# A change to a kernel

A Trainium2 kernel in Tile for eight cores. Each change is traced through the code before it is run; then its result is given, and at the end why.

## The inputs

From the reference program:

~~~python
D_MODEL = 1024
BATCH = 1
SEQ = 512
DEPTH = 2
MEM_LEN = 256
D_FF = 2816
FFN_RES = 0.5
EPS = 1e-6
MIX_W = D_MODEL
CONV_W = D_MODEL // 4
CONV_LEN = 3
HG_HEAD_DIM = 64
HG_W = 3 * D_MODEL // 8
HG_HEADS = HG_W // HG_HEAD_DIM
HG_EXP_CLIP = 80.0
RW_HEAD_DIM = 64
RW_W = MIX_W - CONV_W - HG_W
RW_HEADS = RW_W // RW_HEAD_DIM
RW_DECAY_RANK = 64
RW_A_RANK = 64
RW_G_RANK = 128
RW_PROJ = 3 * RW_W + RW_DECAY_RANK + RW_A_RANK + RW_G_RANK
RW_SPLITS = (RW_W, 2 * RW_W, 3 * RW_W, 3 * RW_W + RW_DECAY_RANK, 3 * RW_W + RW_DECAY_RANK + RW_A_RANK)
RW_DECAY_SCALE = 0.606531
RW_GN_EPS = 64e-5
CONV_PROJ = 3 * CONV_W
HG_PROJ = 4 * HG_W
IN_W = CONV_PROJ + HG_PROJ + RW_PROJ
CHUNK = 64
XA_HEADS = 4
XA_HEAD_DIM = D_MODEL // XA_HEADS
kernel_name = 'hybrid_conv_hgrn2_rwkv7_macaron_memxattn'
_drawn_inputs = setup_float32
def setup_float32(seed: int = 0) -> dict:
    key = jax.random.key(0)
    ks = iter(jax.random.split(key, 40))
    nrm = lambda shape, scale: jax.random.normal(next(ks), shape, jnp.float32) * scale
    gain = lambda shape: 1.0 + nrm(shape, 0.02)
    L, D = DEPTH, D_MODEL
    return {
        'x': nrm((BATCH, SEQ, D), 1.0),
        'mem': nrm((BATCH, MEM_LEN, D), 1.0),
        'ffn1_norm': gain((L, D)),
        'ffn1_w_in': nrm((L, D, 2 * D_FF), D ** -0.5),
        'ffn1_w_out': nrm((L, D_FF, D), D_FF ** -0.5),
        'mix_norm': gain((L, D)),
        'w_mix_in': nrm((L, D, IN_W), D ** -0.5),
        'w_mix_out': nrm((L, MIX_W, D), MIX_W ** -0.5),
        'conv_w': nrm((L, CONV_LEN, CONV_W), CONV_LEN ** -0.5),
        'conv_b': nrm((L, CONV_W), 0.02),
        'hgrn_lb_logits': nrm((L, HG_W), 0.1),
        'hgrn_norm': gain((L, HG_W)),
        'rwkv_mu': jax.random.uniform(next(ks), (L, RW_PROJ), jnp.float32),
        'rwkv_w0': nrm((L, RW_W), 0.5),
        'rwkv_w2': nrm((L, RW_DECAY_RANK, RW_W), RW_DECAY_RANK ** -0.5),
        'rwkv_a0': nrm((L, RW_W), 0.1),
        'rwkv_a2': nrm((L, RW_A_RANK, RW_W), RW_A_RANK ** -0.5),
        'rwkv_g2': nrm((L, RW_G_RANK, RW_W), RW_G_RANK ** -0.5),
        'rwkv_k_k': 0.85 + nrm((L, RW_W), 0.05),
        'rwkv_k_a': 1.0 + nrm((L, RW_W), 0.05),
        'rwkv_r_k': nrm((L, RW_HEADS, RW_HEAD_DIM), 0.1),
        'rwkv_ln_w': gain((L, RW_W)),
        'rwkv_ln_b': nrm((L, RW_W), 0.02),
        'xattn_norm': gain((L, D)),
        'mem_norm': gain((L, D)),
        'xattn_wq': nrm((L, D, D), D ** -0.5),
        'xattn_wkv': nrm((L, D, 2 * D), D ** -0.5),
        'xattn_wo': nrm((L, D, D), D ** -0.5),
        'ffn2_norm': gain((L, D)),
        'ffn2_w_in': nrm((L, D, 2 * D_FF), D ** -0.5),
        'ffn2_w_out': nrm((L, D_FF, D), D_FF ** -0.5),
        'final_norm': gain((D,)),
    }
def setup_float32(seed=0):
    import zlib
    import numpy as np
    out = dict(_drawn_inputs(seed))
    spreads = {}
    factors = {'ffn1_norm': 3.542,
     'conv_b': 4.554,
     'hgrn_lb_logits': 8.0,
     'hgrn_norm': 6.198,
     'rwkv_a0': 2.974,
     'rwkv_k_k': 8.0,
     'rwkv_ln_w': 7.092,
     'rwkv_ln_b': 6.776,
     'xattn_norm': 8.0,
     'mem_norm': 8.0,
     'ffn2_norm': 5.441,
     'final_norm': 2.901}
    for name, (base, spread) in spreads.items():
        noise = np.random.default_rng([zlib.crc32(name.encode()), seed]).standard_normal(out[name].shape)
        drawn = base * np.exp(spread * noise) if base else spread * noise
        out[name] = jnp.asarray(drawn.astype(out[name].dtype))
    for name, factor in factors.items():
        out[name] = (out[name] * factor).astype(out[name].dtype)
    return out
def setup_inputs():
    return {k: jnp.asarray(v).astype(jnp.bfloat16) for k, v in setup_float32(0).items()}
~~~

## The kernel

This version passes the check below. Parts that the changes do not touch are left out, as marked.

~~~python
import numpy as np
import ml_dtypes
import concourse.bass as bass
from concourse import mybir
F32 = mybir.dt.float32
BF = mybir.dt.bfloat16
F16 = mybir.dt.float16
AF = mybir.ActivationFunctionType
OP = mybir.AluOpType
AX = mybir.AxisListType
G8 = [list(range(8))]
ALL = ("core_a", "core_b", "hbm")
D, S, T, KT, FF, FFC = 1024, 512, 64, 8, 2816, 352
TH = T + 2
DECAY = 0.606531
DEBUG = False
def input_shard_spec():
    return {
        "ffn1_w_out": (None, ALL, None),
        "ffn2_w_out": (None, ALL, None),
    }
def _constants():
    p = np.arange(128)
    t = np.arange(64)
    same = (p[:, None] // 64 == p[None, :] // 64).astype(np.float32)
    s_p, t_p = (p % 64)[:, None], t[None, :]
    def level(s, q, n):
        return ((s // (2 * n) == q // (2 * n)) & (s % (2 * n) < n) & (q % (2 * n) >= n)).astype(np.float32)
    parts = {}
    parts["ident"] = np.eye(128)
    parts["ones"] = np.ones((128, 128))
    parts["same"] = same
    parts["mean"] = same / 64.0
# ... lines 34 to 36 left out
    parts["lev1"] = -level(s_p, t_p, 1)
    parts["lev"] = np.concatenate([-level(t_p, s_p, n) for n in (2, 4, 8, 16, 32)], 1)
# ... lines 39 to 41 left out
    parts["hg"] = np.concatenate([level(s_p, t_p, n) for n in (1, 2, 4, 8, 16, 32)] + [(s_p == t_p).astype(np.float32)], 1)
    offs, cols, o = {}, [], 0
    for k, v in parts.items():
        offs[k] = (o, o + v.shape[1])
        o += v.shape[1]
        cols.append(v)
    return np.concatenate(cols, 1).astype(ml_dtypes.bfloat16), offs
def kernel(tc, ins, outs):
    nc = tc.nc
    V, A, P, PE, SY = nc.vector, nc.scalar, nc.gpsimd, nc.tensor, nc.sync
# ... lines 52 to 54 left out
def _body(tc, nc, ins, outs, es):
    V, A, P, PE, SY = nc.vector, nc.scalar, nc.gpsimd, nc.tensor, nc.sync
# ... lines 57 to 63 left out
    def sb(shape, dt=BF, name=None, tag=None, bufs=1):
        cnt[0] += 1
        n = name or f"t{cnt[0]}"
        return cur[-1].tile(list(shape), dt, name=f"{n}_{cnt[0]}", tag=tag or n, bufs=bufs)
# ... lines 68 to 70 left out
    def sw_(shape, dt=F32, name=None, r=0):
        cnt[0] += 1
        n = 4 if dt == F32 else 2
        for d in shape[1:]:
            n *= d
        t = big.tile(list(shape), dt, name=f"{name}_{cnt[0]}", offset=bo[r])
# ... lines 77 to 79 left out
    def at(shape, name, off, dt=F32):
        cnt[0] += 1
        return big.tile(list(shape), dt, name=f"{name}_{cnt[0]}", offset=off)
    def after(dma, inst):
        tc.add_manual_dep(dma.ins, inst.ins.name, mybir.DependencyInfo(mybir.DependencyClass.Sync, mybir.DependencyReason.DATA), reason="load window")
    class phase:
        def __init__(self, name, banks={"ps": 8}):
            self.cm = [tc.sbuf_pool(name=name, bufs=1, reuse_waits="tile")]
            self.keys = list(banks)
            self.cm += [tc.psum_pool(name=f"{name}_{k}", bufs=n, reuse_waits="tile") for k, n in banks.items()]
        def __enter__(self):
            ps_ = [c.__enter__() for c in self.cm]
            cur.append(ps_[0])
            psp.append(dict(zip(self.keys, ps_[1:])))
        def __exit__(self, *a):
            cur.pop()
            psp.pop()
            for c in reversed(self.cm):
                c.__exit__(*a)
    def ps(shape, dt=F32, tag="ps"):
        cnt[0] += 1
        return psp[-1][tag].tile(list(shape), dt, name=f"ps{cnt[0]}", tag=tag)
    def dbg(name, ap, dt=None):
        if DEBUG:
            d = nc.dram_tensor("dbg_" + name, list(ap.shape), ap.dtype)
            SY.dma_start(out=d[tuple(slice(None) for _ in ap.shape)], in_=ap)
    def bc(ap, axis, n):
        a = ap.unsqueeze(axis)
        shape = list(a.shape)
        shape[axis] = n
        return a.to_broadcast(shape)
    def coll(pairs):
        with tc.collective(replica_groups=G8, shared_outs=[o for o, _, _, _ in pairs], sems=len(pairs)) as cc:
            incs = []
            for (o, i, kind, pat), sem in zip(pairs, cc.sems):
                incs.append(cc.remote_dma_broadcast_einops(o, i, remote_sem=sem, **{kind: pat}))
            for (o, i, kind, pat), sem, inc in zip(pairs, cc.sems, incs):
                cc.wait_inc(sem, inc, acquire=[o])
    class Coll:
        def __init__(self, dsts, stream=None):
            self.dsts, self.incs = dsts, []
            self.cm = tc.collective(replica_groups=G8, shared_outs=dsts, sems=len(dsts), stream=stream)
            self.cc = self.cm.__enter__()
        def send(self, src, kind, pat):
            i = len(self.incs)
            self.incs.append(self.cc.remote_dma_broadcast_einops(self.dsts[i], src, remote_sem=self.cc.sems[i], **{kind: pat}))
# ... lines 126 to 134 left out
    C = sb([128, cdata.shape[1]], name="C")
    idb = sb([128, 128], name="idb")
    g1i = sb([8, 128], name="g1i")
    SY.dma_start(out=idb[:], in_=cdram[:, 0:128])
    SY.dma_start(out=g1i[:], in_=ins["ffn1_norm"][0].rearrange("(k p) -> k p", p=128))
    xf = big.tile([128, 4, D], BF, name="xf", offset=0)
    wi0 = pool.tile([128, KT, 704], BF, name="wi", tag="wi")
    swi = ins["ffn1_w_in"][0].rearrange("(k p) n -> p k n", p=128)
    for a in range(4):
        SY.dma_start(out=xf[:, :, 256 * a:256 * a + 256], in_=ins["x"][0].rearrange("(a p) n -> p a n", p=128)[:, :, 256 * a:256 * a + 256])
        for g in range(2):
            SY.dma_start(out=wi0[:, 2 * a:2 * a + 2, 352 * g:352 * g + 352], in_=swi[:, 2 * a:2 * a + 2, bass.ds(pid * FFC + FF * g, FFC)])
    cn = {k: C[:, a:b] for k, (a, b) in offs.items()}
# ... lines 148 to 150 left out
    idh = sb([128, 128], F16, name="idh")
    idh3 = sb([128, T], F16, name="idh3")[:]
# ... lines 153 to 155 left out
    def load_wi(which, l, gate=None, n=4, old=None):
        wi = old or pool.tile([128, KT, 704], BF, name="wi", tag="wi")
        src = ins[which + "_w_in"][l].rearrange("(k p) n -> p k n", p=128)
        for k in range(0, KT, n):
            for g in range(2):
                d = SY.dma_start(out=wi[:, k:k + n, 352 * g:352 * g + 352], in_=src[:, k:k + n, bass.ds(pid * FFC + FF * g, FFC)])
                if gate is not None:
                    after(d, gate)
        return wi
    def load_wo(which, l, gate=None):
        wo = pool.tile([128, 3, D], BF, name="wo", tag="wo")
        d1 = SY.dma_start(out=wo[:, 0:2, :], in_=ins[which + "_w_out"][l][0:256].rearrange("(k p) n -> p k n", p=128))
        d2 = SY.dma_start(out=wo[0:96, 2, :], in_=ins[which + "_w_out"][l][256:352])
        if gate is not None:
# ... lines 170 to 188 left out
    BDt = {}
    for n, dt in [(n, F32) for n in ("sq", "bt", "kt")] + [(n, F16) for n in ("mak", "btm", "ktm", "vp", "A1", "A2", "hv", "kx", "g0", "g1", "g2", "Z0", "Z1", "TT0", "TT1", "NT")]:
        BDt[n] = sb([128, 3, 2, T], dt, name=f"BD{n}")
    KBb = [sb([128, 7, 2, T], F16, name=f"KB{i}") for i in range(3)]
# ... lines 193 to 201 left out
    def setup_consts():
        V.tensor_copy(Cf[:], C[:, 0:704])
        V.tensor_copy(idh[:], ident)
        V.tensor_copy(idh3, cn["idp"])
    def setup_zero():
        P.memset(w2p[:], 0.0)
        P.memset(a2p[:], 0.0)
        for n, dt in [(n, F32) for n in ("sq", "bt", "kt")] + [(n, F16) for n in ("mak", "btm", "ktm", "vp", "A1", "A2", "hv", "kx", "g0", "g1", "g2", "Z0", "Z1", "TT0", "TT1", "NT")]:
            P.memset(BDt[n][:], 0.0)
        for t in KBb:
            P.memset(t[:], 0.0)
    def setup_loads():
# ... lines 214 to 217 left out
        for n in ("ffn1_norm", "mix_norm", "xattn_norm", "mem_norm", "ffn2_norm"):
            SY.dma_start(out=st1[r:r + 16, :], in_=rows(ins[n][:, :], "l (k p) -> (l k) p"))
            o1[n] = r
            r += 16
        SY.dma_start(out=st1[r:r + 8, :], in_=rows(ins["final_norm"][:], "(k p) -> k p"))
# ... lines 223 to 225 left out
        SY.dma_start(out=st2[r:r + 12, :], in_=rows(ins["conv_w"][:, :, :], "l c (j p) -> (l c j) p"))
        o2["conv_w"] = r
        r += 12
        SY.dma_start(out=st2[r:r + 4, :], in_=rows(ins["conv_b"][:, :], "l (j p) -> (l j) p"))
        o2["conv_b"] = r
        r += 4
        for n in ("hgrn_lb_logits", "hgrn_norm", "rwkv_k_k", "rwkv_k_a", "rwkv_ln_w", "rwkv_ln_b"):
            SY.dma_start(out=st2[r:r + 6, :], in_=rows(ins[n][:, :], "l (j p) -> (l j) p"))
            o2[n] = r
            r += 6
        SY.dma_start(out=st2[r:r + 6, :], in_=rows(ins["rwkv_r_k"][:, :, :].rearrange("l h d -> (l h d)"), "(j p) -> j p"))
        o2["rwkv_r_k"] = r
        r += 6
        for n in ("rwkv_w0", "rwkv_a0"):
            SY.dma_start(out=st2[r:r + 6, :], in_=rows(ins[n][:, :], "l (j p) -> (l j) p"))
            o2[n] = r
            r += 6
        for l in range(2):
            m = rows(ins["rwkv_mu"][l], "(j p) -> j p")
            o2["mu", l] = r
            SY.dma_start(out=st2[r:r + 2, :], in_=m[9:11])
            SY.dma_start(out=st2[r + 2:r + 5, :], in_=m[3:6])
            SY.dma_start(out=st2[r + 5:r + 8, :], in_=m[0:3])
            SY.dma_start(out=st2[r + 8:r + 11, :], in_=m[6:9])
            r += 11
        n2 = r
        SY.dma_start(out=w2p[0:64], in_=ins["rwkv_w2"][:, :, :].rearrange("l k n -> k l n"))
        SY.dma_start(out=a2p[64:128], in_=ins["rwkv_a2"][:, :, :].rearrange("l k n -> k l n"))
        SY.dma_start(out=g2s[:], in_=ins["rwkv_g2"][:, :, :].rearrange("l k n -> k l n"))
# ... lines 255 to 273 left out
    def setup_lb2():
        V.tensor_tensor(lbm[:], lbe[:, 0:3], lbe[:, 3:6], OP.add)
        V.reciprocal(lbm[:], lbm[:])
# ... lines 277 to 279 left out
    def sd_of(psum_ap, n, scale, eps):
        sd = sb([128, n], F32, name=f"sd{n}")
        A.activation(sd[:], psum_ap, AF.Sqrt, bias=eps6[:, eps:eps + 1], scale=scale)
        return sd
    def parts(src, shape, hl, name):
        if not hl:
            t = sb(shape, F16, name=name)
            V.tensor_copy(t[:], src)
            return [t]
        hi, lo = sb(shape, BF, name=name), sb(shape, BF, name=name + "l")
        A.copy(hi[:], src)
        V.tensor_tensor(lo[:], src, hi[:], OP.subtract)
        return [hi, lo]
    def sumsq(src, w, hl, tag):
        pn = ps([128, w])
        sq = sb([128, KT, w], F32 if hl else BF, name="nsq", tag=tag)
        A.activation(sq[:], src, AF.Square)
        sr = None
        if hl:
            sr = sb([128, w], F32, name=f"nsr{w}")
            V.tensor_reduce(sr[:], sq[:].rearrange("p k t -> p t k"), axis=AX.X, op=OP.add)
            PE.matmul(pn[:], lhsT=cf["ones"], rhs=sr[:], start=True, stop=True)
        else:
            for k in range(KT):
                PE.matmul(pn[:], lhsT=cn["ones"], rhs=sq[:, k, :], start=(k == 0), stop=(k == KT - 1))
        return pn, sr
    def rmsnorm(gain, dt=F16, tags=(None, None), src=None, w=T):
        src = h if src is None else src
        hg = sb([128, KT, w], F32, name="nhg", tag=tags[1])
        pn, _ = sumsq(src, w, False, tags[0])
        V.tensor_tensor(hg[:], src, bc(gain, 2, w), OP.mult)
        sd = sd_of(pn[:], w, 1.0 / D, 0)
        V.reciprocal(sd[:], sd[:])
        u = sb([128, KT, w], dt, name="u")
        V.tensor_tensor(u[:], hg[:], bc(sd[:], 1, KT), OP.mult)
        return [u]
    def raw_half(i, gain, tag, src=None, w=T, bufs=1):
        src = h if src is None else src
        if i == 0:
            X["u"] = [pool.tile([128, KT, w], BF, name=n, tag=n) for n in ("nu", "nul")]
        u = X["u"]
        k_ = slice(4 * i, 4 * i + 4)
        hg = sb([128, 4, w], F32, name="rhg", tag=tag, bufs=bufs)
        V.tensor_tensor(hg[:], src[:, k_], bc(gain[:, k_], 2, w), OP.mult)
        A.copy(u[0][:, k_], hg[:])
        V.tensor_tensor(u[1][:, k_], hg[:], u[0][:, k_], OP.subtract)
    def raw_scale(tag=None, src=None, w=T):
        pn, sr = sumsq(h if src is None else src, w, True, tag)
        sd = sd_of(pn[:], w, 1.0 / D, 0)
        V.reciprocal(sd[:], sd[:])
        return X["u"], sd, sr
    def preload_sqrt(ap):
        junk = sb([128, 1], F32, name="junk")
        A.activation(junk[:ap.shape[0]], ap, AF.Sqrt, bias=eps6[:ap.shape[0], 0:1], scale=0.0)
    def warm(n):
        pw = ps([128, 512])
        for _ in range(n):
            PE.matmul(pw[:], lhsT=ident, rhs=C[:, 0:512], start=True, stop=True)
    class Norm:
        def __init__(self, gain, w=T, dt=F16, src=None, tags=(None, None)):
            self.gain, self.w, self.src = gain, w, h if src is None else src
            self.hg = sb([128, KT, w], F32, name="nhg", tag=tags[0])
            self.sq = sb([128, KT, w], BF, name="nsq", tag=tags[1])
            self.pn = ps([128, w])
            self.u = pool.tile([128, KT, w], dt, name="nu", tag="nu")
        def piece(self, a, b):
            k_ = slice(a, b)
            A.activation(self.sq[:, k_], self.src[:, k_], AF.Square)
            V.tensor_tensor(self.hg[:, k_], self.src[:, k_], bc(self.gain[:, k_], 2, self.w), OP.mult)
        def add(self, a, b):
            for k in range(a, b):
                PE.matmul(self.pn[:], lhsT=cn["ones"], rhs=self.sq[:, k, :], start=(k == 0), stop=(k == KT - 1))
        def scale(self):
            self.sd = sd_of(self.pn[:], self.w, 1.0 / D, 0)
            V.reciprocal(self.sd[:], self.sd[:])
        def out(self, a, b):
            V.tensor_tensor(self.u[:, a:b], self.hg[:, a:b], bc(self.sd[:], 1, b - a), OP.mult)
# ... lines 357 to 362 left out
    class Gather(Norm):
        def __init__(self, gain, halo=False):
            if not halo:
                X["x"] = pool.tile([128, 8448], F16, name="x8", tag="wq")
# ... lines 367 to 374 left out
            super().__init__(gain)
# ... lines 376 to 387 left out
    class Final(Norm):
# ... lines 389 to 392 left out
        def end(self):
# ... lines 394 to 405 left out
            for i in range(2):
                for a in range(2):
                    (SY, A)[a].dma_start(out=o[a, i], in_=self.fa[i][64 * a:64 * a + 64])
    class MixNorm(Norm):
        def __init__(self):
            super().__init__(g8("mix_norm", 1), w=TH, src=hx[:])
# ... lines 412 to 421 left out
    def ffn_first():
# ... lines 423 to 426 left out
        with phase("ffn", {"ps": 6, "x": 2}), order("PE", "DVE", "Activation"):
            prs = ((0, 352, 128), (128, 480, 128), (256, 608, 96))
            pg = [[ps([128, 512]) for _ in range(2)] for _ in range(3)]
            def spin(n):
                for _ in range(n):
                    PE.matmul(pg[2][1][:].rearrange("p (a b) -> p a b", a=4), lhsT=ident, rhs=bc(ident, 1, 4), start=True, stop=True)
            spin(3)
            junk0 = sb([128, 2], F32, name="junk0")
            A.activation(junk0[:], eps6[:], AF.Square)
# ... lines 436 to 442 left out
            sqj = sb([128, D], BF, name="sqj")
            def load_u(k):
# ... lines 445 to 453 left out
                if 3 <= k < 7:
                    a = k - 3
                    A.activation(sqj[:], xf[:, a, :], AF.Square, accum_out=ss[:, a:a + 1])
# ... lines 457 to 482 left out
            A.activation(ss[:], ss[:], AF.Sqrt, bias=eps6[:, 0:1], scale=1.0 / D)
            V.reciprocal(ss[:], ss[:])
            mss = kvs["mss"]
            A.activation(mss[:], mss[:], AF.Sqrt, bias=eps6[:, 0:1], scale=1.0 / D)
            V.reciprocal(mss[:], mss[:])
            V.tensor_copy(kvs["k32"].rearrange("p (a b) -> p a b", a=2), bc(mss[:], 2, 128))
            rbx = sb([128, 4, 128], F32, name="rbx")
            P.tensor_copy(rbx[:], bc(ss[:], 2, 128))
# ... lines 491 to 562 left out
            def summed(i):
                pr = ps([128, 4, TH])
                for rr in range(8):
                    for q in range(2):
                        mm = PE.matmul(pr[:], lhsT=cn["half"], rhs=R[i][q][:, rr, :, :], start=(rr == 0 and q == 0), stop=(rr == 7 and q == 1))
# ... lines 568 to 585 left out
    def ffn_(which, l, hooks, nxt):
# ... lines 587 to 591 left out
        pg = [[ps([128, 512]) for _ in range(2)] for _ in range(3)]
        for i in range(4):
            for j in range(3):
                for g in range(2):
                    c, cw = 128 * j + 352 * g, cws[j]
                    for k in (2 * i, 2 * i + 1):
                        mm = PE.matmul(pg[j][g][:cw, :], lhsT=wi[:, k, c:c + cw], rhs=U[i][:, :, k % 2, :], start=(k == 0), stop=(k == KT - 1))
                        if "u" in hooks:
                            hooks.pop("u")(mm)
# ... lines 601 to 604 left out
        hid = sb([128, 3, 512], F16, name="hid")
        snd = [sb([128, 8, 2, w], F16, name=f"snd{i}") for i in range(4)]
# ... lines 607 to 634 left out
        for i in range(4):
            pr = ps([128, 2, w])
            for rr in range(8):
                mm = PE.matmul(pr[:], lhsT=cn["half"], rhs=R[i][:, rr, :, :], start=(rr == 0), stop=(rr == 7))
# ... lines 639 to 649 left out
    def kv_load():
# ... lines 651 to 654 left out
        SY.dma_start(out=mi, in_=ins["mem"][0].rearrange("(a p) n -> p a n", p=128))
# ... lines 656 to 658 left out
        kvs.update(pls=[kb[:, 6144:6912], kb[:, 6912:7424].bitcast(F16)], k32=kb[:, 7424:7936].bitcast(F32))
        kvw.extend([mi] + w + [m1[:, 2048:2560].bitcast(F32)])
    def kv_weights():
        for l in range(2):
            kv = ins["xattn_wkv"][l].rearrange("(k p) n -> p k n", p=128)
            for e in range(2):
                SY.dma_start(out=kvw[1 + l][:, :, e, :], in_=kv[:, :, bass.ds(pid * 128 + D * e, 128)])
# ... lines 666 to 671 left out
    def kv_squares(a):
        A.activation(kvs["kb"][:, 6144:7168], kvw[0][:, a, :], AF.Square, accum_out=kvs["mss"][:, a:a + 1])
# ... lines 674 to 680 left out
    def kv_gains(ks):
        kbv = kvs["kbv"]
        for l in range(2):
            gm = g8("mem_norm", l)
            for k in ks:
# ... lines 686 to 689 left out
                else:
                    P.tensor_scalar(w.bitcast(F16), w, gm[:, k:k + 1], None, OP.mult)
    def kv_mm(l, tag, mid=None):
        kbv = kvs["kbv"]
        memT = kbv[0]
        W = [t.rearrange("p k (e n) -> p k e n", e=2) for t in kbv[1:3]] if l == 0 else [kvw[2].bitcast(F16)]
# ... lines 696 to 720 left out
    def kv_vals(l, pv):
        pl, mss = kvs["pls"][l], kvs["mss"]
        vo = (pl[:, 512:768].bitcast(F16) if l == 0 else pl[:, 256:512]).rearrange("p (a d) -> p a d", a=2)
        V.tensor_tensor(vo, pv[:], bc(mss[:], 2, 128), OP.mult)
    def kv_gather():
        for l in range(2):
            KV[l] = pool.tile([128, 8, 512 if l else 768], F16 if l else BF, name=f"KV{l}", tag=f"KV{l}")
        coll([(KV[l][:], kvs["pls"][l], "repeat", AGP) for l in range(2)])
    def load_xq(l, gate=None):
        wq = pool.tile([128, KT, D], BF, name="wq", tag="wq")
        sq = ins["xattn_wq"][l].rearrange("(k p) n -> p k n", p=128)
        for a in range(4):
            d = SY.dma_start(out=wq[:, 2 * a:2 * a + 2], in_=sq[:, 2 * a:2 * a + 2])
            if gate is not None:
                after(d, gate)
        return wq
    def load_xo(l):
        wx = pool.tile([128, KT, D], BF, name="wx", tag="Wo")
        so = ins["xattn_wo"][l].rearrange("(k p) n -> p k n", p=128)
        for a in range(4):
            SY.dma_start(out=wx[:, 2 * a:2 * a + 2], in_=so[:, 2 * a:2 * a + 2])
# ... lines 742 to 745 left out
    def xattn_(l, wq, nxt):
# ... lines 747 to 751 left out
        for i in range(2):
            for d in range(8):
                if hl and i == 1 and d == 4:
                    _, rs, _ = raw_scale()
# ... lines 756 to 762 left out
        qp = [sb([128, 8, T], BF if hl else F16, name=f"qp{q}") for q in range(n)]
        for i in range(2):
            k_ = slice(4 * i, 4 * i + 4)
            if hl:
                V.tensor_tensor(qf[:, k_], pq[:, k_], bc(rs[:], 1, 4), OP.mult)
# ... lines 768 to 771 left out
        Pm = sb([64, 4, 256], F16, name="Pm")
# ... lines 773 to 784 left out
        PT = sb([128, 8, T], F16, name="PT")
        Pf = Pm[:].rearrange("p a b -> p (a b)")
        for hf in range(2):
            V.reciprocal(sm[:, 2 * hf:2 * hf + 2], sm[:, 2 * hf:2 * hf + 2])
            for hh in range(2 * hf, 2 * hf + 2):
                V.tensor_scalar(Pm[:, hh, :], Pm[:, hh, :], sm[:, hh:hh + 1], None, OP.mult)
            pp = ps([128, 4, T], F16)
# ... lines 792 to 795 left out
        vo = KV[l][:, :, 512:768].bitcast(F16) if hl else KV[l][:, :, 256:512]
# ... lines 797 to 800 left out
        av = sb([128, 8, T], F16, name="av")
# ... lines 802 to 817 left out
    hm = cn["same"].rearrange("p (a b) -> p a b", a=2)
# ... lines 819 to 826 left out
    def load_wm(l, segs, gate=None):
        if l not in Wms:
            Wms[l] = [big.tile([128, KT, n], BF, name=f"W{'rhc'[i]}{l}", offset=REG[i]) for i, n in enumerate((NRW, 768, 1536))]
        src = ins["w_mix_in"][l].rearrange("(k p) n -> p k n", p=128)
        for a, b in segs:
            r, o = wplace(a)
            d = SY.dma_start(out=Wms[l][r][:, :, o:o + b - a], in_=src[:, :, a:b])
            if gate is not None:
                after(d, gate)
    def load_mo(l, gate=None):
        Wo = pool.tile([128, KT, D], BF, name="Wo", tag="Wo")
        so = ins["w_mix_out"][l].rearrange("(k p) n -> p k n", p=128)
        for a in range(4):
            d = SY.dma_start(out=Wo[:, 2 * a:2 * a + 2], in_=so[:, 2 * a:2 * a + 2])
            if gate is not None:
# ... lines 842 to 847 left out
    def mixer_(l, Wm, Wo, hooks):
# ... lines 849 to 852 left out
        P3 = [128, 3, T]
        A3 = "p (a b) -> p a b"
        HALF = (slice(0, 64), slice(64, 128))
        def scaled(dst, src, w=T, eng=None):
            if hl:
                V.tensor_tensor(dst, src, bc(rs[:, TH - w:TH], 1, src.shape[1]), OP.mult)
            else:
                (eng or V.tensor_copy)(dst, src)
        YD = BF if hl else F16
        yp = [sb([128, KT, T], YD, name=f"yp{q}") for q in range(nu)]
        def put(ks, src):
            A.copy(yp[0][:, ks], src)
            if hl:
                V.tensor_tensor(yp[1][:, ks], src, yp[0][:, ks], OP.subtract)
        def flat(t, j):
            return t[:, j].rearrange("p a b -> p (a b)")
        def halves(dst, src, eng=A.copy, eng2=None):
            for a in range(2):
                ((eng2 or eng) if a else eng)(dst[HALF[a], :, a, :], src[HALF[a]])
        def proj(pt, i, c, w):
            r, o = wplace(c * 128)
            Wt = Wm[r][:, :, o:o + 128]
            def piece(ks):
                for k in ks:
                    for q in range(nu):
                        PE.matmul(pt[:, i, :], lhsT=Wt[:, k], rhs=u[q][:, k, TH - w:TH], start=(k == 0 and q == 0), stop=(k == KT - 1 and q == nu - 1))
            n = 4 * nu
            return [lambda ks=range(KT * a // nu, KT * (a + 1) // nu): piece(ks) for a in range(nu)]
        def projs(pt, tiles, w=T, i0=0):
            return [f for i, c in enumerate(tiles) for f in proj(pt, i0 + i, c, w)]
        def run(fs):
            for f in fs:
                f()
        todo = []
        def fill(n):
            for _ in range(n):
                if todo:
                    todo.pop(0)()
        def f32(shape, name, tag=None):
            return sb(shape, F32, name=name, tag=tag)
        def f16(shape, name, tag=None):
            return sb(shape, F16, name=name, tag=tag)
        ms = order("PE", "DVE", "Activation", "Pool")
        ms.__enter__()
        mu = PR2[:, o2["mu", l]:o2["mu", l] + 11]
        prw = f32([128, 11, TH], "prw")
        pf = f32([128, 11, T], "pf")
        pfd = f32([128, 11, T], "pfd")
        cur_, prev_ = prw[:, :, 2:TH], prw[:, :, 1:TH - 1]
        def shift(E, a, b):
            E.tensor_tensor(pfd[:, a:b], prev_[:, a:b], cur_[:, a:b], OP.subtract)
            E.tensor_tensor(pfd[:, a:b], pfd[:, a:b], bc(mu[:, a:b], 2, T), OP.mult)
            return E.tensor_tensor(pf[:, a:b], pfd[:, a:b], cur_[:, a:b], OP.add)
        kk_, rr_, vv_ = pf[:, 2:5, :], pf[:, 5:8, :], pf[:, 8:11, :]
        pA0, pA, pB = ps([128, 2, TH], tag="t"), ps([128, 3, TH]), ps([128, 6, TH])
        run(projs(pA0, [27, 28], TH))
        if hl:
            u, rs, sr = raw_scale("pfd", src=hx[:], w=TH)
# ... lines 911 to 914 left out
            A.activation(rsT[:], prt[:], AF.Sqrt, bias=eps6[:, 0:1], scale=1.0 / D)
            V.reciprocal(rsT[:], rsT[:])
        run(projs(pA, [21, 22, 23], TH))
        scaled(prw[:, 0:2], pA0[:], TH)
        shift(V, 0, 2)
        win = f32([128, 2, T], "win")
        A.activation(win[0:64, 0, :], pf[0:64, 0, :], AF.Tanh)
        V.tensor_copy(win[64:128, 0, :], pf[64:128, 0, :])
        A.activation(win[:, 1, :], pf[:, 1, :], AF.Tanh, scale=0.5)
        V.tensor_scalar(win[:, 1, :], win[:, 1, :], 0.5, 0.5, OP.mult, OP.add)
        wp_ = parts(win[:], [128, 2, T], hl, "wain")
        scaled(prw[:, 2:5], pA[:], TH)
        shift(V, 2, 5)
        b_ = projs(pB, [18, 19, 20, 24, 25, 26], TH)
        run(b_[:len(b_) // 2])
        kk1 = f32(P3, "kk1")
        V.tensor_tensor(kk1[:], kk_, bc(p3("rwkv_k_k", l), 2, T), OP.mult)
        for a in range(2):
            P.tensor_tensor(BDt["sq"][HALF[a], :, a, :], kk1[HALF[a]], kk1[HALF[a]], OP.mult)
        def small(dst, w, x):
            for q, t in enumerate(wp_):
                PE.matmul(dst, lhsT=w, rhs=t[:, x, :], start=(q == 0), stop=(q == nu - 1))
        pwa = ps([128, 6, T])
        for j in range(3):
            small(pwa[:, j, :], w2p[:, l, j * 128:(j + 1) * 128], 0)
        for j in range(3):
            small(pwa[:, 3 + j, :], a2p[:, l, j * 128:(j + 1) * 128], 0)
        run(b_[len(b_) // 2:])
        pF = ps(P3, tag="h")
        run(projs(pF, [9, 10]))
        prv = ps([128, 3], tag="y")
        for j in range(3):
            PE.matmul(prv[:, j:j + 1], lhsT=flat(BDt["sq"], j), rhs=cf["ones"][:, 0:1], start=True, stop=True)
        run(projs(pF, [11], T, 2))
        if hl:
            kv1 = kv_mm(1, "t")
        pC = ps(P3, tag="h")
        def q_piece(i, ks):
            for k in ks:
                for q in range(nu):
                    PE.matmul(pC[:, i, :], lhsT=Wm[2][:, k, (6 + i) * 128:(7 + i) * 128], rhs=u[q][:, k, 2:TH], start=(k == 0 and q == 0), stop=(k == KT - 1 and q == nu - 1))
        g = [lambda i=i, a=a: q_piece(i, range(a, a + 2)) for i in range(3) for a in range(0, KT, 2)]
        if not hl:
            run(g)
            g = []
        sw = f32([128, 6, T], "sw")
        for j in range(6):
            A.activation(sw[:, j], pwa[:, j], AF.Tanh, bias=wah[:, 6 * (j // 3) + 3 * l + j % 3:6 * (j // 3) + 3 * l + j % 3 + 1], scale=0.5)
        V.tensor_scalar(sw[:, 0:3], sw[:, 0:3], 0.5, 0.5, OP.mult, OP.add)
        a_ = sw[:, 3:6, :]
        cs = f32(P3, "cs")
        V.tensor_tensor_scan(cs[:].rearrange("p a b -> p (a b)"), rmask[:].rearrange("p a b -> p (a b)"), sw[:, 0:3, :].rearrange("p a b -> p (a b)"), 0.0, OP.mult, OP.add)
        EPx = f32([128, 3, 65], "EPx")
        P.memset(EPx[:, :, 0:1], 1.0)
        EN = f32(P3, "EN")
        A.activation(EN[:], cs[:], AF.Exp, scale=DECAY)
        A.activation(EPx[:, :, 1:65], cs[:], AF.Exp, scale=-DECAY)
        PC = EPx[:, :, 64]
        pV = ps(P3)
        hvp = f16(P3, "hvp")
        wv_ = Wm[1][:, :, 384:768].rearrange("p k (j a e) -> p k j a e", j=3, a=2)
        def pv_piece(hh, ks):
            for k in ks:
                for q in range(nu):
                    PE.matmul(pV[HALF[hh], :, :], lhsT=u[q][:, k, 2:TH], rhs=wv_[:, k, :, hh, :], start=(k == 0 and q == 0), stop=(k == KT - 1 and q == nu - 1))
        def pv_end():
# ... lines 981 to 984 left out
            halves(BDt["hv"], hvp, P.tensor_copy)
# ... lines 986 to 996 left out
        V.tensor_tensor(ba[:], kk1[:], a_, OP.mult)
        V.tensor_scalar(rinv[:], prv[:], 1e-24, None, OP.max)
        V.reciprocal(rinv[:], rinv[:])
        AR = f32([128, 3, 2, T], "AR")
        for a in range(2):
            V.tensor_tensor(BDt["bt"][HALF[a], :, a, :], ba[HALF[a]], EN[HALF[a]], OP.mult)
        V.tensor_tensor(AR[:, :, 0, :], kk1[:], EPx[:, :, 0:64], OP.mult)
# ... lines 1004 to 1006 left out
        scaled(ff_, pF[:], T)
# ... lines 1008 to 1012 left out
        pN = ps(P3, tag="t")
        for j in range(3):
            PE.matmul(pN[:, j], lhsT=flat(BDt["bt"], j), rhs=AR[:, j, 0], start=True, stop=True)
        dPC = sw_(P3, F32, "dPC")
        P.tensor_tensor(dPC[:], bc(cf["idp"], 1, 3), bc(PC, 2, T), OP.mult)
        sur = f32(P3, "sur")
        P.tensor_tensor(sur[:], bc(cn["su"], 1, 3), bc(rinv[:], 2, T), OP.mult)
        ka = f32(P3, "ka")
        P.tensor_tensor(ka[:], a_, bc(p3("rwkv_k_a", l), 2, T), OP.mult)
        P.tensor_tensor(ka[:], ka[:], bc(omka[:, 3 * l:3 * l + 3], 2, T), OP.add)
        k2 = f32(P3, "k2")
        P.tensor_tensor(k2[:], ka[:], kk_, OP.mult)
        for a in range(2):
            P.tensor_tensor(BDt["kt"][HALF[a], :, a, :], k2[HALF[a]], EN[HALF[a]], OP.mult)
        AR0h = f16(P3, "AR0h")
        P.tensor_copy(AR0h[:], AR[:, :, 0, :])
        if hl:
            kv_gather()
        V.tensor_scalar(nrinv[:], rinv[:], -1.0, None, OP.mult)
        scaled(prw[:, 5:11], pB[:], TH)
        if l == 1:
            xp = sw_([128, 3, 3, T], name="xp")
            V.tensor_scalar(ex[:, 1], ff_, -80.0, 40.0, OP.max, OP.add)
            V.tensor_scalar(ex[:, 1], ex[:, 1], 0.0, None, OP.min)
            V.tensor_scalar(ex[:, 2], ff_, -1.0, 40.0, OP.mult, OP.min)
            A.activation(xp[:], ex[:], AF.Exp)
        pbt = ps(P3)
        for j in range(3):
            PE.matmul(pbt[:, j], lhsT=flat(BDt["bt"], j), rhs=dPC[:, j], start=True, stop=True)
        NT = f16(P3, "NT")
        V.tensor_tensor(NT[:], pN[:], sur[:], OP.mult)
        lev = cn["lev"].rearrange("p (n b) -> p n b", n=5)
        for a in range(2):
            V.tensor_tensor(BDt["TT1"][HALF[a], :, a, :], NT[HALF[a]], bc(cn["lev1"][HALF[a]], 1, 3), OP.mult)
        pT = ps(P3, tag="t")
        for j in range(3):
            PE.matmul(pT[:, j], lhsT=flat(BDt["TT1"], j), rhs=idh3, start=True, stop=False)
            PE.matmul(pT[:, j], lhsT=idh[:], rhs=idh3, start=False, stop=True)
        pv_piece(0, range(4, 8))
        NTb = BDt["NT"]
        V.tensor_copy(NTb[HALF[0], :, 0, :], NT[HALF[0]])
        (V.tensor_copy if hl else A.copy)(NTb[HALF[1], :, 1, :], NT[HALF[1]])
        if l == 1:
            V.tensor_tensor(xp[:, 2], xp[:, 2], bc(lb1[:], 2, T), OP.mult)
            V.tensor_tensor(xp[:, 1], xp[:, 1], xp[:, 2], OP.add)
            V.tensor_scalar(xp[:, 0], xp[:, 0], 1.0, None, OP.add)
            A.activation(ln[:], xp[:, 0:2], AF.Ln)
        Tp = f16(P3, "Tp0")
        V.tensor_copy(Tp[:], pT[:])
        TTp = f16(P3, "TTp0")
        V.tensor_tensor(TTp[:], NT[:], bc(cn["lev1"], 1, 3), OP.mult)
        V.tensor_tensor(TTp[:], TTp[:], bc(idh3, 1, 3), OP.add)
        tb = BDt["TT0"]
        for a in range(2):
            V.tensor_copy(tb[HALF[a], :, a, :], TTp[HALF[a]])
# ... lines 1068 to 1072 left out
        rbm = f32(P3, "rbm", "sur")
        P.tensor_tensor(rbm[:], bc(cn["rb"], 1, 3), bc(rinv[:], 2, T), OP.mult)
        vvh = f16(P3, "vvh")
        P.tensor_copy(vvh[:], vv_)
        kf = f16(P3, "kf")
        P.tensor_scalar(kf[:], thf[:, 0:3], -0.5, 0.5, OP.mult, OP.add)
        if l == 1:
            P.tensor_tensor(kf[:], kf[:], bc(oml[:], 2, T), OP.mult)
# ... lines 1081 to 1084 left out
        EX = sw_([128, 8, 192], F16, name="EX")
        payh = f16([128, 196], "payh")
# ... lines 1087 to 1108 left out
        def hg_kx():
            pk_ = ps(P3, tag="h")
            pkx.append(pk_)
            for j in range(3):
                for a in range(2):
                    PE.matmul(pk_[HALF[a], j, :], lhsT=EX[:, 6, j * 64:(j + 1) * 64], rhs=idh[:, 64 * a:64 * a + 64], start=True, stop=True)
            halves(BDt["kx"], pk_)
        def hg_state():
            pHh = ps(P3)
            for j in range(3):
                PE.matmul(pHh[:, j], lhsT=flat(BDt["kx"], j), rhs=hvp[:, j], start=True, stop=True)
            A.copy(payh[:, 0:192].rearrange(A3, a=3), pHh[:])
        avm = f16([128, 2, 3, T], "avm")
        atm, vp = avm[:, 0], avm[:, 1]
        btm = sw_(P3, F16, "btm")
        wp = sw_(P3, F16, "wp")
        mrk = sw_(P3, F16, "mrk", r=1)
        def op_at():
            pat_ = ps([128, 2, 3, T])
            for j in range(3):
                for a in range(2):
                    PE.matmul(pat_[HALF[a], 0, j, :], lhsT=AR0h[:, j], rhs=idh[:, 64 * a:64 * a + 64], start=True, stop=True)
            for j in range(3):
                for a in range(2):
                    PE.matmul(pat_[HALF[a], 1, j, :], lhsT=vvh[:, j], rhs=cn["center"][:, 64 * a:64 * a + 64], start=True, stop=True)
            A.copy(avm[:], pat_[:])
            halves(BDt["vp"], vp, P.tensor_copy)
        def op_bt():
            V.tensor_tensor(btm[:], pbt[:], bc(nrinv[:], 2, T), OP.mult)
            halves(BDt["btm"], btm, P.tensor_copy)
        def r_sub():
            V.tensor_tensor(pfd[:, 5:8], prev_[:, 5:8], cur_[:, 5:8], OP.subtract)
        def r_mul():
            V.tensor_tensor(pfd[:, 5:8], pfd[:, 5:8], bc(mu[:, 5:8], 2, T), OP.mult)
# ... lines 1143 to 1147 left out
        def op_m():
            for j in range(3):
                PE.matmul(pM2[:, j], lhsT=flat(BDt["kt"], j), rhs=AR[:, j, 0], start=True, stop=True)
        def op_mak():
            for a in range(2):
                V.tensor_tensor(BDt["mak"][HALF[a], :, a, :], pM2[HALF[a]], bc(cn["su"][HALF[a]], 1, 3), OP.mult)
        def op_kt():
            pkt = ps(P3)
            for j in range(3):
                PE.matmul(pkt[:, j], lhsT=flat(BDt["kt"], j), rhs=dPC[:, j], start=True, stop=True)
            halves(BDt["ktm"], pkt)
        def op_w():
            pw = ps(P3)
            for j in range(3):
                PE.matmul(pw[:, j], lhsT=flat(BDt["mak"], j), rhs=vp[:, j], start=True, stop=True)
            A.copy(wp[:], pw[:])
        def kb_copy():
            for j in range(3):
                for a in range(2):
                    P.tensor_copy(KBb[j][HALF[a], 6, a, :], kf[HALF[a], j, :])
        qh = f16(P3, "qh")
# ... lines 1169 to 1180 left out
        for n in range(5):
# ... lines 1182 to 1184 left out
            zb_ = BDt[f"Z{n % 2}"]
            Z = f16(P3, f"Zp{n % 2}")
            V.tensor_tensor(Z[:], pZ[:], bc(lev[:, n], 1, 3), OP.mult)
            halves(zb_, Z, A.copy if hl or n else V.tensor_copy, V.tensor_copy)
            run(slots[2 * n])
            if n < 4:
# ... lines 1191 to 1194 left out
                Tp = f16(P3, f"Tp{(n + 1) % 2}")
# ... lines 1196 to 1200 left out
            tb = BDt[f"TT{(n + 1) % 2}"]
            V.tensor_copy(tb[HALF[0], :, 0, :], pTT[HALF[0]])
            A.copy(tb[HALF[1], :, 1, :], pTT[HALF[1]])
            if n < 4:
                TTp = f16(P3, f"TTp{(n + 1) % 2}")
                A.copy(TTp[:], pTT[:])
            run(slots[2 * n + 1])
            if n == 2:
                allh = sw_([128, 8, 196], F16, name="allh", r=1)
                allp = sw_([128, 8, 384], F16, name="allp", r=1)
# ... lines 1211 to 1216 left out
        halves(BDt["A1"], pa1, V.tensor_copy, A.copy)
        A2 = sw_(P3, F16, "A2")
        V.tensor_copy(A2[:], pa2[:])
        run(late)
        pay = sw_([128, 384], F16, "pay", r=1)
        pG, pH = ps(P3, tag="t"), ps(P3, tag="t")
        for j in range(3):
            PE.matmul(pG[:, j], lhsT=flat(BDt["A1"], j), rhs=btm[:, j], start=True, stop=True)
        for j in range(3):
            PE.matmul(pH[:, j], lhsT=flat(BDt["btm"], j), rhs=A2[:, j], start=True, stop=False)
            PE.matmul(pH[:, j], lhsT=flat(BDt["ktm"], j), rhs=vp[:, j], start=False, stop=True)
# ... lines 1228 to 1234 left out
        if hl:
            run(g)
            q_end()
        pM1 = ps(P3, tag="t")
        for j in range(3):
            PE.matmul(pM1[:, j], lhsT=flat(BDt["bt"], j), rhs=AR[:, j, 1], start=True, stop=True)
        pM3 = ps(P3, tag="t")
        for j in range(3):
            PE.matmul(pM3[:, j], lhsT=flat(BDt["kt"], j), rhs=AR[:, j, 1], start=True, stop=True)
        halves(BDt["A2"], A2, V.tensor_copy, A.copy)
        kb_copy()
        Q7 = f16(P3, "Q7")
# ... lines 1247 to 1253 left out
        d_ = projs(pD, [15, 16, 17, 0, 1])
        def take(fs, n):
            for _ in range(min(len(fs), (n * nu + 1) // 2)):
                fs.pop(0)()
        hgm = cn["hg"].rearrange("p (n t) -> p n t", n=7)
        pO = ps(P3, tag="h")
        pB2 = ps([128, 4, TH], tag="h")
        c_ = projs(pB2, [2, 3, 4, 5], TH)
# ... lines 1262 to 1265 left out
        def att_k(j):
            for a in range(2):
                s = HALF[a]
                V.tensor_tensor(KBb[j][s, 0:6, a, :], EX[s, 0:6, j * 64:(j + 1) * 64], bc(kf[s, j, :], 1, 6), OP.mult)
# ... lines 1270 to 1274 left out
        def att_m(pat):
            attm = sb([128, 7, T], F16, name="attm", bufs=2)
            V.tensor_tensor(attm[:], pat[:], hgm, OP.mult)
            return attm
        def att_o(j, attm):
            for i in range(7):
                PE.matmul(pO[:, j], lhsT=flat(BDt["hv"], j), rhs=attm[:, i], start=(j == 0 and i == 0), stop=False, skip_group_check=True)
        QX = sw_([128, 6, 192], F16, "QX")
        mrb = sw_(P3, F16, "mrb", r=1)
        V.tensor_tensor(mrb[:], pM1[:], rbm[:], OP.mult)
        att_k(0)
        V.tensor_tensor(QX[:, 0:3], EX[:, 0:3], bc(qf, 1, 3), OP.mult)
        V.tensor_tensor(mrk[:], pM3[:], bc(cn["rk"], 1, 3), OP.mult)
        V.tensor_tensor(QX[:, 3:6], EX[:, 3:6], bc(qf, 1, 3), OP.mult)
# ... lines 1289 to 1297 left out
        hist = at([128, 8, 3, T], "hist", e0, F16)
# ... lines 1299 to 1303 left out
        gbs = [BDt[n] for n in ("g0", "g1", "g2", "Z0", "Z1", "TT0")]
        V.tensor_copy(hist[:, 1], allp[:, 0, 192:384].rearrange(A3, a=3))
        def gb(c):
            gsrc = allp[:, c, 0:192].rearrange(A3, a=3)
            A.copy(gbs[c - 1][HALF[0], :, 0, :], gsrc[HALF[0]])
            (P.tensor_copy if c < 4 else A.copy)(gbs[c - 1][HALF[1], :, 1, :], gsrc[HALF[1]])
# ... lines 1310 to 1318 left out
        def hg_p(c):
            P.tensor_tensor(hg2[:], hgst[:, c, 1:3], bc(decs[:, c, 1:3], 2, T), OP.mult)
# ... lines 1321 to 1334 left out
        P.tensor_tensor(rkb[:], rkb[:], bc(p3("rwkv_r_k", l), 2, T), OP.mult)
        P.tensor_tensor(lw[:], gg[:], bc(p3("rwkv_ln_w", l), 2, T), OP.mult)
# ... lines 1337 to 1340 left out
        for j in range(3):
            PE.matmul(pR[:, j], lhsT=flat(BDt["A1"], j), rhs=mrb[:, j], start=True, stop=True)
        Rh = sw_(P3, F16, "Rh", r=1)
        pYl = ps(P3, tag="y")
        for j in range(3):
            PE.matmul(pYl[:, j], lhsT=flat(BDt["A2"], j), rhs=mrb[:, j], start=(j == 0), stop=False, skip_group_check=True)
            PE.matmul(pYl[:, j], lhsT=flat(BDt["vp"], j), rhs=mrk[:, j], start=False, stop=False, skip_group_check=True)
# ... lines 1348 to 1361 left out
        run(d_)
# ... lines 1363 to 1376 left out
        def state(dst, src, engs):
            for a in range(2):
                engs[a](dst[HALF[a], :, a, :], src[HALF[a], bass.ds(pid, 1)].rearrange("p c a b -> p (c a) b"))
        S0, H0 = BDt["mak"], BDt["kx"]
# ... lines 1381 to 1386 left out
        def means(sq, tag):
            pm = ps([64, 3, 2], tag=tag)
            for j in range(3):
                PE.matmul(pm[:, j], lhsT=sq[:, j], rhs=cn["mean"][:, 0:128:64], start=True, stop=True)
            return pm
        def spread(r, tag):
            pr = ps(P3, tag=tag)
            for j in range(3):
                for a in range(2):
                    PE.matmul(pr[HALF[a], j], lhsT=r[:, j, a:a + 1].to_broadcast([64, 64]), rhs=cf["ident"][0:64, 0:64], start=True, stop=True)
# ... lines 1397 to 1401 left out
        A.activation(ysq[:], pYl[:], AF.Square)
# ... lines 1403 to 1408 left out
        P.tensor_tensor(bon[:], bon[:], bc(p3("rwkv_ln_b", l), 2, T), OP.add)
        P.tensor_tensor(bon[:], bon[:], gg[:], OP.mult)
        P.tensor_tensor(gh[:], gh[:], bc(hnh[:, 3 * l:3 * l + 3], 2, T), OP.mult)
        pvv = means(ysq, "t")
        run(c_)
# ... lines 1414 to 1417 left out
        V.reciprocal(yrs[:], yrs[:])
# ... lines 1419 to 1423 left out
        yl = f32(P3, "yl", "kk1")
# ... lines 1425 to 1437 left out
        A.activation(osq[:], pO[:], AF.Square)
# ... lines 1439 to 1448 left out
        V.reciprocal(ors[:], ors[:])
# ... lines 1450 to 1453 left out
        put(slice(0, 2), zc[:])
        out_mm(range(0, 2))
        V.tensor_tensor(ol[:], ol[:], por[:], OP.mult)
        put(slice(2, 5), ol[:])
# ... lines 1458 to 1461 left out
            V.tensor_tensor(h[:, 4 * i:4 * i + 4], h[:, 4 * i:4 * i + 4], po[:, 4 * i:4 * i + 4], OP.add)
            if hl:
                raw_half(i, g8("xattn_norm", l), "pf")
                continue
            if i == 0:
                xn = Norm(g8("xattn_norm", l), tags=("pf", "pfd"))
            xn.piece(4 * i, 4 * i + 4)
        if not hl:
            for i in range(2):
                xn.add(4 * i, 4 * i + 4)
            xn.scale()
            for i in range(2):
                xn.out(4 * i, 4 * i + 4)
            X["u"] = [xn.u]
        ms.__exit__(None, None, None)
    Wos, wqs, wxs = {}, {}, {}
    ffn_first()
    dbg("h1", h)
    Wos[0] = None
    for l in range(2):
        def w_shift(i, l=l):
            if l == 0:
                wqs[0] = load_xq(0, i)
        def w_late(i, l=l):
            wis["ffn2", l] = load_wi("ffn2", l, i)
            wos["ffn2", l] = load_wo("ffn2", l, i)
        def w_ffn2(i):
            load_wm(1, WSEG[5:7], i)
        def w_in(i):
            wis["ffn1", 1] = load_wi("ffn1", 1, n=2, old=wis["ffn2", 0])
        def w_ffn1(i):
            wos["ffn1", 1] = load_wo("ffn1", 1, i)
            Wos[1] = load_mo(1, i)
        def w_sum1(i):
            load_wm(1, WSEG[7:], i)
            wqs[1] = load_xq(1, i)
        mixer(l, Wos[l], {"shift": w_shift, "late": w_late})
        dbg(f"h2_{l}", h)
        wxs[l] = load_xo(l)
        if l == 0:
            load_wm(1, WSEG[:5])
        xattn(l, wqs[l], lambda: Gather(g8("ffn2_norm", l)))
        dbg(f"h3_{l}", h)
        if l == 0:
            ffn("ffn2", 0, {"u": w_ffn2, "in": w_in}, lambda: Gather(g8("ffn1_norm", 1), True))
            dbg("h4_0", h)
            ffn("ffn1", 1, {"u": w_ffn1, "sum": w_sum1}, MixNorm)
            dbg("h5", h)
        else:
            ffn("ffn2", 1, {}, Final)
    dbg("h4_1", h)
~~~

## The check

Each version is built for the chip and then run in the instruction-level simulator with its race detector on. The run must end, and the outputs must be finite and agree with the reference within bounds. A version can fail by a data race, a semaphore race, a deadlock, NaN or inf, wrong values, a read of memory that it has not written, or a refusal by the build. The simulator fills memory that was never written with NaN and refuses most reads of bytes that still belong to an earlier tile. Tile gives a tile its slot at its first write; tiles of one tag take their slots in the order in which the code first writes them, while other ready work may be reordered; a deadlock over slots is found when the kernel is built.

## Change 1, to the kernel above

~~~diff
--- before.py
+++ after.py
@@ -929,8 +929,6 @@
         run(b_[:len(b_) // 2])
         kk1 = f32(P3, "kk1")
         V.tensor_tensor(kk1[:], kk_, bc(p3("rwkv_k_k", l), 2, T), OP.mult)
-        for a in range(2):
-            P.tensor_tensor(BDt["sq"][HALF[a], :, a, :], kk1[HALF[a]], kk1[HALF[a]], OP.mult)
         def small(dst, w, x):
             for q, t in enumerate(wp_):
                 PE.matmul(dst, lhsT=w, rhs=t[:, x, :], start=(q == 0), stop=(q == nu - 1))
@@ -942,10 +940,10 @@
         run(b_[len(b_) // 2:])
         pF = ps(P3, tag="h")
         run(projs(pF, [9, 10]))
+        run(projs(pF, [11], T, 2))
         prv = ps([128, 3], tag="y")
         for j in range(3):
             PE.matmul(prv[:, j:j + 1], lhsT=flat(BDt["sq"], j), rhs=cf["ones"][:, 0:1], start=True, stop=True)
-        run(projs(pF, [11], T, 2))
         if hl:
             kv1 = kv_mm(1, "t")
         pC = ps(P3, tag="h")
@@ -960,6 +958,8 @@
         sw = f32([128, 6, T], "sw")
         for j in range(6):
             A.activation(sw[:, j], pwa[:, j], AF.Tanh, bias=wah[:, 6 * (j // 3) + 3 * l + j % 3:6 * (j // 3) + 3 * l + j % 3 + 1], scale=0.5)
+        for a in range(2):
+            A.activation(BDt["sq"][HALF[a], :, a, :], kk1[HALF[a]], AF.Square)
         V.tensor_scalar(sw[:, 0:3], sw[:, 0:3], 0.5, 0.5, OP.mult, OP.add)
         a_ = sw[:, 3:6, :]
         cs = f32(P3, "cs")
@@ -1028,6 +1028,11 @@
         P.tensor_copy(AR0h[:], AR[:, :, 0, :])
         if hl:
             kv_gather()
+        NT = f16(P3, "NT")
+        V.tensor_tensor(NT[:], pN[:], sur[:], OP.mult)
+        lev = cn["lev"].rearrange("p (n b) -> p n b", n=5)
+        for a in range(2):
+            V.tensor_tensor(BDt["TT1"][HALF[a], :, a, :], NT[HALF[a]], bc(cn["lev1"][HALF[a]], 1, 3), OP.mult)
         V.tensor_scalar(nrinv[:], rinv[:], -1.0, None, OP.mult)
         scaled(prw[:, 5:11], pB[:], TH)
         if l == 1:
@@ -1039,11 +1044,6 @@
         pbt = ps(P3)
         for j in range(3):
             PE.matmul(pbt[:, j], lhsT=flat(BDt["bt"], j), rhs=dPC[:, j], start=True, stop=True)
-        NT = f16(P3, "NT")
-        V.tensor_tensor(NT[:], pN[:], sur[:], OP.mult)
-        lev = cn["lev"].rearrange("p (n b) -> p n b", n=5)
-        for a in range(2):
-            V.tensor_tensor(BDt["TT1"][HALF[a], :, a, :], NT[HALF[a]], bc(cn["lev1"][HALF[a]], 1, 3), OP.mult)
         pT = ps(P3, tag="t")
         for j in range(3):
             PE.matmul(pT[:, j], lhsT=flat(BDt["TT1"], j), rhs=idh3, start=True, stop=False)
~~~

### Trace

1. The hunks in order.
 - Hunk 1 deletes the two Pool multiplies that write the halves of `BDt["sq"]` (SBUF, F32, [128,3,2,64]) from `kk1`.
 - Hunk 2 moves `run(projs(pF, [11], T, 2))` ahead of `prv`; it touches PSUM tags "h" and "y".
 - Hunk 3 adds two `A.activation(BDt["sq"][HALF[a], :, a, :], kk1[HALF[a]], AF.Square)` after the six Tanh activations into `sw`.
 - Hunks 4 and 5 move `NT`, `lev` and the two `BDt["TT1"]` writes from after the `pbt` matmuls to just after `kv_gather()`.

2. Hunk 2, the projection. `projs(pF, [11], T, 2)` calls `proj(pt, 2, 11, 64)`, which writes `pF[:, 2, :]`. Trips k=0..7 accumulate, with start at k=0 and stop at k=7. Tiles 9 and 10 fill indices 0 and 1 and are finished before it. Index 2 still exists in P3 = [128,3,64], and `scaled(ff_, pF[:], T)` reads it much later. `pF` already has its slot from the earlier line, so "h" order is unchanged; "y" gets `prv` at the first `prv` matmul. This closes.

3. Hunk 3, operand legality. ScalarE reads `kk1` in SBUF and writes SBUF F32, both at the same start partition (0 or 64). Shapes are [64,3,64] on both sides. Tanh, Square and Exp are all used on this engine elsewhere. Legal.

4. Who writes `BDt["sq"]` before it is read? In the new order the code reads:
 - `kk1` is formed by `V.tensor_tensor(kk1[:], kk_, ...)`;
 - `small(...)`, then `pF`;
 - `PE.matmul(prv[:, j:j + 1], lhsT=flat(BDt["sq"], j), rhs=cf["ones"][:, 0:1], start=True, stop=True)` for j=0,1,2;
 - `sw` Tanh for j=0..5;
 - only then the two Square activations into `BDt["sq"]`.
 The old writer stood before the matmuls; the new one stands after them. Tile derives dependencies from the order in which the code issues accesses, so the Square becomes a write that waits for the matmul's read, and the matmul does not wait for the Square. It is ordered, hence no race, but in the wrong direction.

5. What does the matmul read at l=0? `flat` takes all 128 columns of block j, including the off-diagonal halves that the mixer lines never write. Those rest on `setup_zero`, which does `P.memset(BDt[n][:], 0.0)` for "sq". Its call site is left out, but the whole tile is zeroed there, so the bytes are written rather than uninitialised. No other printed line writes "sq". Thus at l=0 all of `BDt["sq"]` is 0 and `prv` is 0 in all three columns.

6. Effect downstream. `V.tensor_scalar(rinv[:], prv[:], 1e-24, None, OP.max)` gives 1e-24, and `V.reciprocal(rinv[:], rinv[:])` gives about 1e24, finite in F32. `sur = su * rinv` is about 1e24 where the mask `su` is nonzero and 0 elsewhere. `NT` is F16: `V.tensor_tensor(NT[:], pN[:], sur[:], OP.mult)`. `pN` is a product of `kk1`-based terms of ordinary size, so the result is near 1e24 in magnitude, against an F16 maximum of 65504. The F16 store overflows to inf.

7. Does inf become NaN? `BDt["TT1"]` takes `NT * lev1`, and `lev1` is `-level(s_p, t_p, 1)`, nonzero only for pairs with s even and t = s+1. Taking `su` as the strictly upper mask its name suggests (its line is left out), an entry such as s=0, t=2 has `NT` infinite and `lev1` zero, and inf * 0 is NaN. `TTp = NT * lev1` does the same. The `pT` matmul spreads that NaN. Independently, `btm` in F16 is `pbt * nrinv` with `nrinv` near -1e24, also infinite, and multiplies against zeros of block-diagonal operands in `pG`. Non-finite values follow without dependence on the schedule.

8. At l=1 the matmul would read layer 0's squares, also wrong, but layer 0 has already failed.

9. Hunks 4 and 5. `pN` and `sur` are both issued before the new `NT` line; `rinv` is ready. `lev` is first needed in the n-loop, later. `NT` waits on Pool's `sur`, which waits on `su` and `rinv` only, so VectorE does not wait on anything behind itself. `TT1` is read by the `pT` matmuls, still after. `pN` only frees earlier. `pbt` has no dependence on them. This closes.

10. Weighing: Steps 2, 3 and 9 close. The reversed write and read of `BDt["sq"]` is certain on every schedule: a zero norm, a reciprocal of 1e24, F16 overflow, then inf times 0. A merely finite wrong result would need the F16 store to saturate, and the Trainium skill does not say that it does. The forecast is NaN or inf on the way, with wrong values as the lesser alternative.

Verdict before the run: it produces NaN or inf (chance of passing: 2 in 100).

### Result

The version produced NaN or inf.

~~~text
concourse.bass_interp.WorkerFailure: Worker process crashed during simulation: 1 (exit code 1), 2 (exit code 1), 3 (exit code 1), 4 (exit code 1), 5 (exit code 1), 6 (exit code 1), 7 (exit code 1), 8 (exit code 1)
Worker 1 raised bass_rust.NonfiniteError: NT_145_1175 has 6048 nonfinite elements, 49.21875%
(The other workers' errors are in this exception's `raised`, and on stderr.)
~~~

## Trying a fix

Steps 4 to 6 found it: `NT_145_1175` is the overflowed F16 `NT`. The message's 6048 elements, 49.21875% of 12288, are three strict 64 by 64 triangles in one 64-partition half. The two Squares must precede the `prv` matmuls; placed directly ahead, they stay on ScalarE.

~~~diff
--- before.py
+++ after.py
@@ -942,4 +942,6 @@
         run(projs(pF, [9, 10]))
         run(projs(pF, [11], T, 2))
+        for a in range(2):
+            A.activation(BDt["sq"][HALF[a], :, a, :], kk1[HALF[a]], AF.Square)
         prv = ps([128, 3], tag="y")
         for j in range(3):
@@ -959,6 +961,4 @@
         for j in range(6):
             A.activation(sw[:, j], pwa[:, j], AF.Tanh, bias=wah[:, 6 * (j // 3) + 3 * l + j % 3:6 * (j // 3) + 3 * l + j % 3 + 1], scale=0.5)
-        for a in range(2):
-            A.activation(BDt["sq"][HALF[a], :, a, :], kk1[HALF[a]], AF.Square)
         V.tensor_scalar(sw[:, 0:3], sw[:, 0:3], 0.5, 0.5, OP.mult, OP.add)
         a_ = sw[:, 3:6, :]
~~~

The `prv` matmuls now wait for both Squares, which wait only for `kk1` and earlier ScalarE work, so no cycle of waits arises. The six Tanh activations into `sw` follow them and need only `pwa`. `rinv` is then formed from this layer's squares, and `NT` stays in F16 range. No tile or slot is added. The early `NT` block has its inputs by then. What remains is a fault in left-out lines that the overflow hid. Chance of passing: 93 in 100.

The patched version passed the check.

The run confirms that both Squares can stay on ScalarE once they precede `prv`; it was not run on a chip. The patch cures the fault and gives up only their place after the Tanhs. No run tested the moved projection or `NT` block alone. Reading the count as triangles guesses at `su`, whose line is left out. "need only `pwa`" is false: the Tanhs also read `wah`. "wait only for `kk1`" omits earlier accesses to `BDt["sq"]`.

## Why change 1 failed

The deciding rule is Tile's own: dependencies follow the order in which the code issues accesses, so a write placed after a read waits for it. Before the change, the two Pool multiplies stood ahead of the `prv` matmuls; change 1 put both Squares after them.

On a chip the same order would take the norm from the old contents of `BDt["sq"]` (zeros at l=0), so the result is harmed too, as the printed code shows; not run.

The trace in hindsight. The forecast was right, by the real cause. Step 4 decided it, and steps 5 and 6 gave the arithmetic.

Step 9 is false in saying that `sur` "waits on `su` and `rinv` only": `order("PE", "DVE", "Activation", "Pool")` covers Pool, and the `dPC` multiply, which reads `PC`, is issued there before `sur`. The body of `order` is left out, and the finding does not depend on this. The patched version keeps the early `NT` block and passed.

The result settles step 10's doubt about saturation: `NT` is nonfinite. Step 5 rested on the unseen call of `setup_zero`. Step 7's later inf times 0 was not needed for the failure, and step 8 was not run.

To carry over. When a change moves a producer to another line, on the same engine or on another, check that its new place still precedes the first reader in code order; Tile orders a late write after the read and, where the tile was already written, the reader takes the old contents.
